# A change to a kernel

A Trainium2 kernel in raw Bass. Each change is traced through the code before it is run; then its result is given, and at the end why.

## The inputs

From the reference program:

~~~python
D_MODEL = 1024
BATCH = 1
SEQ = 256
DEPTH = 2
N_A_LAYERS = DEPTH // 2
N_B_LAYERS = DEPTH - N_A_LAYERS
D_FF = 2816
CHUNK = 128
GMLP_HALF = 2 * D_MODEL
GMLP_GROUPS = 16
GMLP_GROUP_DIM = GMLP_HALF // GMLP_GROUPS
N_HEADS = 8
QK_NOPE = 128
QK_ROPE = 64
V_DIM = 128
KV_RANK = 256
Q_RANK = 512
Q_BLOCK = 128
ROPE_THETA = 10000.0
RMS_EPS = 1e-6
LN_EPS = 1e-5
NEG_INF = -1e30
DEPTH_2 = 1
RET_HEADS = 4
RET_DK = 64
RET_DV = 128
RET_QK = RET_HEADS * RET_DK
RET_V = RET_HEADS * RET_DV
FOX_HEADS = 8
FOX_DH = 64
FOX_W = FOX_HEADS * FOX_DH
D_FF_2 = -(-8 * D_MODEL // (3 * 256)) * 256
ROPE_BASE = 10000.0
EPS = 1e-6
IN_SIZES = (RET_QK, RET_QK, RET_V, RET_V, FOX_W, FOX_W, FOX_W, FOX_HEADS, D_MODEL, D_MODEL)
IN_COLS = sum(IN_SIZES)
_drawn_inputs = setup_inputs
def setup_inputs(seed=0):
    out = dict(first_inputs(seed))
    for name, value in second_inputs(seed + 1).items():
        if name != "x":
            out[name + "_2"] = value
    return out
def setup_inputs(seed=0):
    import zlib
    import numpy as np
    out = dict(_drawn_inputs(seed))
    spreads = {}
    factors = {'ffn_post_g': 3.545,
     'mix_pre_g': 2.775,
     'gmlp_ln_g': 6.568,
     'gmlp_ln_b': 6.641,
     'gmlp_b_s': 4.179,
     'kv_norm_g': 4.416,
     'kv_a_norm_g': 4.601,
     'mla_q_norm_g': 8.0,
     'g_mix_2': 6.411,
     'g_ret_norm_2': 8.0,
     'g_fox_q_2': 8.0,
     'g_fox_k_2': 8.0,
     'g_ffn_2': 7.154}
    for name, (base, spread) in spreads.items():
        noise = np.random.default_rng([zlib.crc32(name.encode()), seed]).standard_normal(out[name].shape)
        drawn = base * np.exp(spread * noise) if base else spread * noise
        out[name] = __import__('jax').numpy.asarray(drawn.astype(out[name].dtype))
    for name, factor in factors.items():
        out[name] = (out[name] * factor).astype(out[name].dtype)
    return out
~~~

## The kernel

This version passes the check below. Parts that the changes do not touch are left out, as marked.

~~~python
from contextlib import ExitStack
import math
import numpy as np
import concourse.bass as bass
from concourse import mybir
ALU = mybir.AluOpType
ACT = mybir.ActivationFunctionType
AX_X = mybir.AxisListType.X
F32 = mybir.dt.float32
F32R = mybir.dt.float32r
I32 = mybir.dt.int32
P = 128
BANK = 512
SLOTS = 6
UNIT = 1024
# ... lines 16 to 36 left out
    half = rope // 2
# ... lines 38 to 47 left out
def build(nc, a, out):
    S, D = a["x"].shape[1:]
    TT = S // P
    KC = D // P
    F = a["ffn_w_gate"].shape[-1]
    FT = 256
    NF = F // FT
    HALF = a["gmlp_ln_g"].shape[-1]
    GROUPS = a["gmlp_w_s"].shape[1]
    GD = HALF // GROUPS
    R_KV = a["kv_a_norm_g"].shape[0]
    R_Q = a["mla_q_norm_g"].shape[1]
    ROPE = a["w_dkv"].shape[1] - R_KV
# ... lines 61 to 73 left out
    with ctx:
# ... lines 75 to 77 left out
        def sem(name):
            if name not in sems:
                sems[name] = ctx.enter_context(nc.semaphore(name))
            return sems[name]
# ... lines 82 to 84 left out
        kthi = sb("kthi", [P, 16, S], F32R)
        ktlo = sb("ktlo", [P, 16, S], F32R)
        hthi = sb("hthi", [P, 2, S], F32R)
        htlo = sb("htlo", [P, 2, S], F32R)
# ... lines 89 to 91 left out
        hid = sb("hid", [P, TT, FT])
        ident = sb("ident", [P, P])
        mask = sb("mask", [P, 3 * P])
        gcol = sb("gcol", [P, P])
        half_neg = sb("half_neg", [P, 40])
# ... lines 97 to 101 left out
        ps = ctx.enter_context(nc.psum_tensor("ps", [P, 8, BANK], F32))
        def view(at, *dims):
            n = math.prod(dims)
            v = arena[:, at:at + n]
            names = "abcd"[:len(dims)]
            if len(dims) == 1:
                return v
            return v.rearrange(f"p ({' '.join(names)}) -> p {' '.join(names)}", **dict(zip(names[1:], dims[1:])))
# ... lines 110 to 143 left out
        f_high_low = whi[:, 4, 0:16 * KC].rearrange("p (c n) -> p c n", n=16)
        cos2, sin2 = sb("cos2", [P, TT, RH]), sb("sin2", [P, TT, RH])
# ... lines 146 to 151 stand in the diff
        for names, ap in (
            (("ffn00", "ffn01", "ffn10", "ffn11"), a["ffn_pre_g"].rearrange("l f (c p) -> (l f c) p", p=P)),
            (("mix0", "mix1"), a["mix_pre_g"].rearrange("l (c p) -> (l c) p", p=P)),
# ... lines 155 to 170 left out
        def st(name, n=1):
            if name not in cols:
                cols[name] = (at[0], n)
                at[0] += n
                assert at[0] <= 400
            c, n = cols[name]
            return stat[:, c:c + n]
# ... lines 178 to 183 left out
        def pre(k, t):
            root(f"pre_{k}{t}", 1.0 / D, RMS_EPS)
        def post(k, t, by):
            root(f"post_{k}{t}", 1.0, RMS_EPS / by ** 2, signals=2, halves=2)
            square_scale[f"post_{k}{t}"] = 1.0 / math.sqrt(D) / by
        def after_ffn(k, following):
            post(k, 0, 0.5); post(k, 1, 0.5); pre(following, 0); pre(following, 1)
# ... lines 191 to 217 left out
        slot_used = [sem(f"slot_used{i}") for i in range(SLOTS)]
# ... lines 219 to 234 left out
        def _(sp):
            use = [0] * SLOTS
            def take(s):
                use[s] += 1
                return use[s] - 1
            def load(s, n, first, second):
                if not (isinstance(n, int) and n == 0):
                    sp.wait_ge(lo_done[s], n)
                for dst, src in (first, second):
                    sp.dma_start(dst, src).then_inc(raw_in[s], 16)
# ... lines 245 to 249 left out
            def rows(s, n, w, c):
                wc = w[:, bass.ds(c, 1), :].rearrange("p c n -> p (c n)")
                load(s, n, (raw[:, s, 0:512], wc[:, 0:512]), (raw[:, s, 512:1024], wc[:, 512:1024]))
            def chunked(w):
                return w.rearrange("(c p) n -> p c n", p=P)
            def ffn_first(w_gate, w_up):
# ... lines 256 to 261 stand in the diff
                    rows(4 + f, take(4 + f), down, f)
                for s in range(4):
                    gate_up(s, take(s), gate, up, FT)
                ahead, behind = [n - 1 for n in use[:4]], [n - 1 for n in use[4:]]
                parts = len(between) + 1
                for part in range(parts):
                    with sp.Fori(1 + part * (NF - 2) // parts, 1 + (part + 1) * (NF - 2) // parts) as j:
                        for s in range(4):
                            gate_up(s, j + ahead[s], gate, up, j * FT + FT)
                        for f in range(2):
                            rows(4 + f, j + behind[f], down, j * 2 + f)
                    if part < len(between):
# ... lines 274 to 283 stand in the diff
            def tile512(s, n, w, col):
                load(s, n, (pair(s)[:, 0, :], w[:, 2 * s, bass.ds(col, BANK)]),
                     (pair(s)[:, 1, :], w[:, 2 * s + 1, bass.ds(col, BANK)]))
            def wide(w, col0, tiles):
                base = list(use)
# ... lines 289 to 300 left out
            sp.dma_start(ident[:], a["c_ident"]).then_inc(sem("ident_in"), 16)
            r, n, ap = gain_rows[0]
            sp.dma_start(grow[r:r + n, :], ap).then_inc(sem("early_in"), 16)
            sp.dma_start(freq, a["c_freq"]).then_inc(sem("pos_in"), 16)
            with nc.allow_non_contiguous_dma(reason="256 positions"):
                sp.dma_start(pos_i[:], a["positions"][0].rearrange("(t p) -> p t", p=P)).then_inc(sem("pos_in"), 16)
            sp.dma_start(h[:, 0, :], tokens(0)).then_inc(sem("x_in0"), 16)
            ffn_first(a["ffn_w_gate"][0, 0], a["ffn_w_up"][0, 0])
            sp.dma_start(h[:, 1, :], tokens(1)).then_inc(sem("x_in1"), 16)
            posts = [0]
            def load_post(g):
                k = posts[0]
                if k >= 2:
                    sp.wait_ge(sem("h_new"), 4 * (k - 1))
                sp.dma_start(gpost[:, k % 2, :], g.partition_broadcast(P)).then_inc(sem(f"gpost_in{k % 2}"), 16)
                posts[0] += 1
            def load_ws(half):
                sp.wait_ge(sem("gcol_ready"), 2)
                sp.wait_ge(sem("rope_ready"), 1)
                g = slice(half * GROUPS // 2, (half + 1) * GROUPS // 2)
                sp.dma_start(ws_sb[:, g, :], a["gmlp_w_s"][0, g].rearrange("g t c -> t g c")).then_inc(sem("ws_in"), 16)
            def load_constants():
                sp.dma_start(mask[:], a["c_mask"]).then_inc(sem("mask_in"), 16)
                sp.dma_start(cos2[:], a["c_cos"].rearrange("(t p) d -> p t d", p=P)).then_inc(sem("rope2_in"), 16)
                sp.dma_start(sin2[:], a["c_sin"].rearrange("(t p) d -> p t d", p=P)).then_inc(sem("rope2_in"), 16)
                sp.dma_start(bfor[:], a["b_forget_2"][0].partition_broadcast(P)).then_inc(sem("bfor_in"), 16)
            def load_ln(dst, src, half):
                cut = slice(half * HALF // 2, (half + 1) * HALF // 2)
# ... lines 329 to 399 left out
            for t in range(TT):
                for half in range(2):
                    sp.wait_ge(sem("h_new"), 29 + 2 * t + half)
                    cut = slice(half * BANK, (half + 1) * BANK)
# ... lines 404 to 435 left out
        def _(act):
            use = [0] * SLOTS
            seen = {}
            own = [0]
            def count(name, by=1):
                seen[name] = seen.get(name, 0) + by
                return seen[name]
            def high(s, n, gain=None, width=None, each=None):
                act.wait_ge(raw_in[s], n * 32 + 32)
                if not (isinstance(n, int) and n == 0):
                    act.wait_ge(slot_used[s], n)
                if gain is not None:
                    for c in range(2):
                        cut, k = slice(c * BANK, c * BANK + (width or BANK)), gain_col[gain] + 2 * s + c
# ... lines 450 to 455 left out
            def take(s):
                use[s] += 1
                return use[s] - 1
            def highs(slots, gain=None, width=None):
                for s in slots:
                    high(s, take(s), gain, width)
            def following(gain=None, width=None):
                return lambda s: high(s, take(s), gain, width)
# ... lines 464 to 466 left out
            def tile0():
                act.wait_ge(sem("tile0_done"), count("tile0_done"))
            def ffn_first(name, pre):
                more = following(name)
                act.wait_ge(*rooted(pre + "0"))
                tile0()
                gated_tile(0, pre)
                for s in range(3):
                    more(s)
                act.wait_ge(*rooted(pre + "1"))
                act.wait_ge(slot_used[3], use[3])
                gated_tile(1, pre)
                more(3)
            def ffn_rest(name, pre, then=None):
                base, b = [n - 1 for n in use], seen.get("hid_full", 0)
                def turned_hidden(j):
                    act.wait_ge(sem("hid_full"), j + (b + 1))
# ... lines 484 to 491 stand in the diff
                        high(s, j + base[s], name)
                    act.wait_ge(slot_used[3], j + base[3])
                    for t in range(TT):
                        gated_tile(t, pre)
                    high(3, j + base[3], name)
                    for s in (4, 5):
                        high(s, j + base[s])
# ... lines 499 to 520 stand in the diff
                if sum_before[name]:
                    act.wait_ge(sem("sum_ready"), sum_before[name])
                nc.scalar.activation(sq_out[:, t, 0:src.shape[-1]] if part is None
                                     else sq_out[:, t, part * BANK:(part + 1) * BANK], src, ACT.Square,
                                     scale=square_scale.get(name, 1.0), accum_out=st("s_" + name)[:, part or 0:(part or 0) + 1]).then_inc(sem("sum_ready"), 1)
            def acc_squares(name, t, half):
                if half == 0:
                    act.wait_ge(sem("acc_half"), count("acc_half"))
                squares(ps[:, 2 * t + half, :], f"{name}{t}", t, half)
            def h_squares(name, t):
                count("h_new", 2)
                act.wait_ge(sem("h_new"), seen["h_new"])
                squares(h[:, t, :], f"{name}{t}", t, None)
            def flip_high(t, bank, at=0):
# ... lines 535 to 549 stand in the diff
                h_squares(pre, 1)
            def after_rows(post, pre, done, then):
                then(0)
                then(1)
                if not post:
                    count("tile0_done")
# ... lines 556 to 562 left out
                if post:
                    acc_squares(post, 1, 0)
                flip_high(0, 7, 4)
                if post:
# ... lines 567 to 572 stand in the diff
            def wide(pairs, gain, root, func, dst, then, opening, between=None):
                base = list(use)
                def tile(i, par, more, first=False):
# ... lines 576 to 586 left out
                    act.wait_ge(slot_used[3], i * 2 + (base[3] + par))
# ... lines 588 to 607 left out
            act.wait_ge(sem("x_in0"), 16)
# ... lines 609 to 612 left out
            highs([0, 1, 2, 3], "ffn00")
            act.wait_ge(sem("x_in1"), 16)
# ... lines 615 to 628 stand in the diff
                    nc.scalar.copy(wst[:, 4 * r:4 * r + 4, :].rearrange("p g t -> p (g t)"), ps[:, r, :]
                                   ).then_inc(sem("wst_ready"), 1)
            wide(4, "mix0", "pre_mix0", ACT.Gelu_apprx_tanh, lambda t, c: vu[:, t, bass.ds(c, BANK)], following(), True,
                 spatial_weights)
            highs([4, 5])
            for r in range(GROUPS // 2):
                act.wait_ge(sem("flip_full"), count("flip_full"))
                nc.scalar.copy(kthi[:, 2 * r:2 * r + 2, :].rearrange("p c n -> p (c n)"), ps[:, 6 + r % 2, :]
                               ).then_inc(sem("flip_high"), 1)
                if r >= 2 and r < 7:
# ... lines 639 to 648 stand in the diff
            def ckv_out(t):
                act.wait_ge(*rooted(f"pre_kv{t}"))
                nc.scalar.activation(ckv[:, t, :], ps[:, 4 + t, 0:R_KV + ROPE], ACT.Copy,
# ... lines 652 to 664 left out
            nc.scalar.copy(kthi[:, 8:10, :].rearrange("p c n -> p (c n)"), ps[:, 6, :]).then_inc(sem("flip_high"), 1)
            act.wait_ge(sem("krt_full"), 1)
            nc.scalar.copy(krt, ps[:, 7, 0:S]).then_inc(sem("krt_ready"), 1)
            act.wait_ge(*gate_up_done)
            for t in range(TT):
                gated_tile(t, "pre_kv")
# ... lines 671 to 674 left out
            for half in range(2):
                for b in range(2):
                    act.wait_ge(sem("knt_full"), 2 * half + b + 1)
                    nc.scalar.copy(knt[:, 4 * half + 2 * b:4 * half + 2 * b + 2, :].rearrange("p c n -> p (c n)"),
                                   ps[:, 4 + b, :]).then_inc(sem("knt_ready"), 1)
                if half == 0:
# ... lines 681 to 688 stand in the diff
                act.wait_ge(*rooted(f"pre_mix1{t}"))
# ... lines 690 to 709 left out
            def queries_out(half):
                act.wait_ge(slot_used[UQ[4 * half + 3]], q_uses[half])
# ... lines 712 to 738 left out
            def outputs_high(i):
                act.wait_ge(sem("flip_full"), count("flip_full"))
                nc.scalar.copy(kthi[:, i:i + 2, :].rearrange("p c n -> p (c n)"), ps[:, 7, :]
                               ).then_inc(sem("flip_high"), 1)
            def between_heads(i):
# ... lines 744 to 750 left out
                if i == H - 1:
                    highs(WO[6:8])
            exponentials("mla", MLA_SCALE, p_sb, pt_sb, lambda i, t: st(f"mla_sum{i % 2}", TT)[:, t:t + 1], between_heads)
# ... lines 754 to 763 stand in the diff
                           ).then_inc(hi_done[4], 1)
            take(4)
            f_done = latest(4)
# ... lines 767 to 770 left out
            def mix2_half(n, t):
                if t:
                    act.wait_ge(*latest(3))
# ... lines 774 to 778 left out
            mix2_out(0, 0, ACT.Silu).then_inc(sem("mix_read"), 1)
# ... lines 780 to 782 left out
            act.wait_ge(*latest(3))
            mix2_out(0, 1, ACT.Silu).then_inc(sem("mix_read"), 1)
            more(3)
            for n in range(1, 4):
# ... lines 787 to 793 left out
                act.wait_ge(*latest(3))
# ... lines 795 to 844 left out
                               ).then_inc(sem("flip_high"), 1)
# ... lines 846 to 887 left out
            count("tile0_done")
            flip_high(0, 4)
            flip_high(0, 5, 4)
            flip_high(1, 6)
            flip_high(1, 7, 4)
# ... lines 893 to 900 stand in the diff
            use = [0] * SLOTS
            seen = {}
            own = [0]
            def count(name, by=1):
                seen[name] = seen.get(name, 0) + by
                return seen[name]
# ... lines 907 to 911 left out
            def f32(x):
                return x.bitcast(F32)
            def low(s, n, gain=None, width=None, each=None):
                dve.wait_ge(hi_done[s], n + 1)
                if gain is not None:
                    for c in range(2):
                        cut, k = slice(c * BANK, c * BANK + (width or BANK)), gain_col[gain] + 2 * s + c
# ... lines 919 to 928 left out
            def take(s):
                use[s] += 1
                return use[s] - 1
            def lows(slots, gain=None, width=None):
                for s in slots:
                    low(s, take(s), gain, width)
            def following(gain=None, width=None):
                return lambda s: low(s, take(s), gain, width)
            def gated_tile(t, pre, n):
                dve.wait_ge(sem("silu_done"), n)
                nc.vector.scalar_tensor_tensor(out=hid[:, t, :], in0=ps[:, 4 + t, FT:2 * FT], scalar=st(f"r_{pre}{t}"),
                                               in1=hid[:, t, :], op0=ALU.mult, op1=ALU.mult
                                               ).then_inc(sem("hid_ready"), 1)
            def ffn_first(name, pre):
                more = following(name)
                count("tile0_done")
                gated_tile(0, pre, count("silu_done"))
                for s in range(3):
                    more(s)
                gated_tile(1, pre, count("silu_done"))
                more(3)
            def ffn_rest(name, pre, then=None):
                base, b, b_ht = [n - 1 for n in use], seen["silu_done"] - 2, seen.get("ht_high", 0)
                def turned_hidden(j):
                    dve.wait_ge(sem("ht_high"), j + (b_ht + 1))
                    nc.vector.tensor_tensor(htlo[:].rearrange("p c n -> p (c n)"), ps[:, 6, :],
                                            f32(hthi[:]).rearrange("p c n -> p (c n)"), ALU.subtract
                                            ).then_inc(sem("ht_low"), 1)
# ... lines 957 to 964 stand in the diff
                        low(s, j + base[s], name)
                    for t in range(TT):
                        gated_tile(t, pre, j * 2 + (b + t + 1))
                    low(3, j + base[3], name)
                    for s in (4, 5):
                        low(s, j + base[s])
                    turned_hidden(j)
# ... lines 972 to 991 stand in the diff
                return slot_used[s], use[s]
            def acc_gained(post, k, t, half):
                dve.wait_ge(*sums(f"{post}{t}", half + 1))
                if t == 0 and half == 0:
                    dve.wait_ge(sem(f"gpost_in{k % 2}"), 16 * (k // 2 + 1))
                cut = slice(half * BANK, (half + 1) * BANK)
                mark(nc.vector.tensor_tensor(fg[:, t, cut], ps[:, 2 * t + half, :], gpost[:, k % 2, cut], ALU.mult))
            def renew(name, t):
                dve.wait_ge(*rooted(f"{name}{t}"))
                settle()
                for half in range(2):
                    cut = slice(half * BANK, (half + 1) * BANK)
                    nc.vector.scalar_tensor_tensor(out=h[:, t, cut], in0=fg[:, t, cut], scalar=st(f"r_{name}{t}"),
                                                   in1=h[:, t, cut], op0=ALU.mult, op1=ALU.add).then_inc(sem("h_new"), 1)
            def tile0():
                dve.wait_ge(sem("tile0_done"), count("tile0_done"))
            def flip_low(t, bank, at=0):
                dve.wait_ge(sem("flip_high"), count("flip_high"))
                cut = slice(t * P, (t + 1) * P)
                nc.vector.tensor_tensor(ktlo[:, at:at + 4, cut], ps[:, bank, :].rearrange("p (c n) -> p c n", c=4),
                                        f32(kthi[:, at:at + 4, cut]), ALU.subtract).then_inc(sem("kt_ready"), 1)
            def flip_low_pair(c, bank):
                dve.wait_ge(sem("flip_high"), count("flip_high"))
# ... lines 1015 to 1027 stand in the diff
                flip_low(1, 6)
                flip_low(1, 7, 4)
            def after_rows(post, k, done, then):
                def renewed(t):
                    if post:
                        renew(post, t)
                    else:
                        for half in range(2):
                            cut = slice(half * BANK, (half + 1) * BANK)
# ... lines 1037 to 1041 left out
                    count("tile0_done")
# ... lines 1043 to 1054 left out
                else:
                    dve.wait_ge(*done)
# ... lines 1057 to 1059 left out
            def wide(pairs, gain, then):
                base = list(use)
# ... lines 1062 to 1113 left out
            flip_low(0, 6)
            flip_low(0, 7, 4)
# ... lines 1116 to 1127 stand in the diff
            for k in range(2 * V_TILES):
                if k + 1 < 2 * V_TILES:
                    lows([0, 1, 2, 3], "mix0")
# ... lines 1131 to 1144 left out
                if V_TILES <= k < V_TILES + TT:
                    t = k - V_TILES
                    nc.vector.tensor_scalar(v_sb[:, t, :], v_sb[:, t, :], mv[:, t, 0:1], st("r_ln")[:, t:t + 1],
                                            ALU.subtract, ALU.mult).then_inc(sem("v_normed"), 1)
# ... lines 1149 to 1159 left out
            for r in range(GROUPS // 2):
# ... lines 1161 to 1163 left out
                if r == 0:
                    lows([4, 5])
                if r >= 2 and r < 7:
# ... lines 1167 to 1176 stand in the diff
            count("tile0_done")
            for s in range(3):
# ... lines 1179 to 1200 left out
                gated_tile(t, "pre_kv", count("silu_done"))
# ... lines 1202 to 1206 left out
            for half in range(2):
                dve.wait_ge(*v_done[half])
                nc.vector.tensor_copy(v_mla[:, :, half * 512:(half + 1) * 512], ps[:, 6:8, :]).then_inc(sem("v_read"), 1)
                if half == 0:
# ... lines 1211 to 1218 stand in the diff
            uq_low(1)
            count("tile0_done")
# ... lines 1221 to 1284 left out
                                                      op0=ALU.mult, op1=ALU.add)
            softmax("mla", MLA_SCALE, p_sb, mla_mask, between_heads)
# ... lines 1287 to 1296 stand in the diff
            nc.vector.tensor_tensor(f_raw, f_raw, gcol[:, k:k + KC].unsqueeze(2).to_broadcast([P, KC, 8]), ALU.mult
                                    ).then_inc(sem("f_gained"), 1)
# ... lines 1299 to 1301 left out
            count("tile0_done")
# ... lines 1303 to 1461 left out
            flip_low(1, 7, 4)
            lows(OUT2[4:6])
# ... lines 1464 to 1475 stand in the diff
        @block.tensor
        def _(pe):
            use = [0] * SLOTS
            seen = {}
            def count(name, by=1):
                seen[name] = seen.get(name, 0) + by
                return seen[name]
            def product(dst, lhs, rhs, first, last):
                nc.tensor.matmul(dst, lhs[0], rhs[0], start=first, stop=False)
                nc.tensor.matmul(dst, lhs[0], rhs[1], start=False, stop=False)
                return nc.tensor.matmul(dst, lhs[1], rhs[0], start=False, stop=last)
            def kt(c, t=None):
                cut = slice(0, S) if t is None else slice(t * P, t * P + P)
                return kthi[:, c, cut], ktlo[:, c, cut]
            def ht(c, t):
                return hthi[:, c, t * P:t * P + P], htlo[:, c, t * P:t * P + P]
            def slot(s, cut):
                return cut(whi[:, s, :]), cut(wlo[:, s, :])
            def made(s, n):
                pe.wait_ge(lo_done[s], n + 1)
            def take(s):
                use[s] += 1
                return use[s] - 1
# ... lines 1499 to 1508 left out
            def flip_h(k, t):
                def renewed(b):
                    if k:
                        pe.wait_ge(sem("h_new"), 4 * (k - 1) + 2 * t + b + 1)
                    elif b == 0:
                        pe.wait_ge(sem(f"x_in{t}"), 16)
                flip(t, lambda c, t: h[:, t, c * P:(c + 1) * P], ready=renewed)
# ... lines 1516 to 1524 left out
            def opening(k, n_of, width=BANK):
                base = seen["kt_ready"] - 2
                for t in range(TT):
# ... lines 1528 to 1539 left out
                    if t == 0:
                        ins.then_inc(sem("tile0_done"), 1)
# ... lines 1542 to 1548 left out
            def row_unit(slots, c, last):
# ... lines 1550 to 1553 left out
                ins.then_inc(slot_used[s], 1)
            def end_rows(slots, chunks, k):
                tail = range(chunks - 4, chunks)
                for t in range(TT):
                    for c in tail[:2]:
# ... lines 1559 to 1561 left out
                        if t:
                            ins.then_inc(slot_used[slots[c]], 1)
                    for half in range(2):
                        for c in tail[2:]:
# ... lines 1566 to 1570 left out
                            if t and half:
                                ins.then_inc(slot_used[slots[c]], 1)
                        if half == 0:
                            ins.then_inc(sem("acc_half"), 1)
                    if t == 0:
                        ins.then_inc(sem("tile0_done"), 1)
            def hid_turn(bank, t, at):
                for c in range(2):
                    ins = nc.tensor.transpose(ps[:, bank, at(c):at(c) + P], hid[:, t, c * P:(c + 1) * P], ident[:])
                return ins
            def ffn_first(k):
# ... lines 1582 to 1608 stand in the diff
                        made(s, j + base[s])
                        for c in range(2):
# ... lines 1611 to 1613 left out
                        if t:
                            ins.then_inc(slot_used[s], 1)
                    return ins
                pe.wait_ge(sem("hid_ready"), b + 1)
# ... lines 1618 to 1620 left out
                down(0, first=True)
                hid_flip(1)
                with pe.Fori(2, NF - 1) as j:
# ... lines 1624 to 1653 stand in the diff
                    pe.wait_ge(sem("wide_read"), i * 2 + (b + par + 1))
                    if first:
                        opening(k, lambda s: base[s])
# ... lines 1657 to 1672 left out
            flip_h(0, 0)
            pe.wait_ge(sem("gcol_ready"), 1)
            ffn_first(0)
# ... lines 1676 to 1683 stand in the diff
                    turn(r, lambda c: ws_sb[:, 4 * r + c, :]).then_inc(sem("wst_full"), 1)
# ... lines 1685 to 1693 left out
            def gmlp_out(r):
                pe.wait_ge(sem("kt_ready"), kt_base + r + 1)
                for c in (2 * r, 2 * r + 1):
# ... lines 1697 to 1700 left out
                    ins.then_inc(slot_used[s], 1)
# ... lines 1702 to 1717 left out
            pe.wait_ge(sem("kt_ready"), kt_base + GROUPS // 2)
# ... lines 1719 to 1726 stand in the diff
            pe.wait_ge(sem("ckv_ready"), TT)
# ... lines 1728 to 1741 left out
            pe.wait_ge(sem("hid_ready"), seen["hid_ready"] + TT)
            for half in range(2):
# ... lines 1744 to 1757 left out
                for t in range(TT):
                    for c, s in enumerate(units):
                        ins = product(ps[:, 6 + t, :], kt(8 + c, t),
                                      slot(s, lambda x: x.rearrange("p (h n) -> p h n", h=4)[:, :, P:2 * P]), c == 0, c == 1)
                        if t == TT - 1:
# ... lines 1763 to 1770 stand in the diff
            for t in range(TT):
                pe.wait_ge(sem("qlat_ready"), t + 1)
                flip(t, lambda c, t: qlat[:, t, c * P:(c + 1) * P], (6 + t,))
            pe.wait_ge(sem("kt_ready"), seen["kt_ready"])
# ... lines 1775 to 1784 left out
            def q_nope(half, b):
                units = UQ[4 * half:4 * half + 4]
                for e in range(2):
                    at_ = (2 * b + e) * QW
                    for c, s in enumerate(units):
                        ins = product(ps[:, NOPE_BANK[half][b], e * S:(e + 1) * S], slot(s, lambda x: x[:, at_:at_ + P]), kt(c),
                                      c == 0, c == 3)
                        if b and e:
                            ins.then_inc(slot_used[s], 1)
# ... lines 1794 to 1855 left out
            attention("mla", mla_scores, mla_output, p_sb, "mla_p_ready", pt_sb, mla_out)
# ... lines 1857 to 1864 stand in the diff
            def mix2_tile(n):
# ... lines 1866 to 1870 left out
            def mix2_half(n, t):
                pe.wait_ge(sem("mix_read"), 2 * (n - (2 if n < 7 else 1)) + t + 1)
                for s in range(4):
# ... lines 1874 to 1878 left out
                    if t:
                        ins.then_inc(slot_used[s], 1)
# ... lines 1881 to 1896 left out
            ins.then_inc(slot_used[4], 1)
# ... lines 1898 to 2036 left out
                    ins.then_inc(sem("tile0_done"), 1)
# ... lines 2038 to 2066 left out
~~~

## The check

Each version is built for the chip and then run in the instruction-level simulator with its race detector on. The run must end, and the outputs must be finite and agree with the reference within bounds. A version can fail by a data race, a semaphore race, a deadlock, NaN or inf, wrong values, a read of memory that it has not written, or a refusal by the build. The simulator fills memory that was never written with NaN and refuses most reads of bytes that still belong to an earlier tile.

## Change 1, to the kernel above

~~~diff
--- before.py
+++ after.py
@@ -146,6 +146,9 @@
         bfor = sb("bfor", [P, 8])
         logf, cum = view(o + 5888, 3, TT * 8), view(o + 5936, TT, 8)
         ncumt = view(o + 5632, S)[0:8]
+        def extra(k):
+            return view(1152 if k < 2 else 5248, 2, UNIT)
+        xhi, xlo = (x[:, 8:16, :].rearrange("p (f c) n -> p f (c n)", f=2) for x in (kthi, ktlo))
         gain_col = {}
         gain_rows = []
         row = 0
@@ -256,6 +259,7 @@
                 gate, up = chunked(w_gate), chunked(w_up)
                 for s in range(4):
                     gate_up(s, take(s), gate, up, 0)
+            ffns = [0]
             def ffn_rest(w_gate, w_up, w_down, between=(), following=None):
                 gate, up, down = chunked(w_gate), chunked(w_up), chunked(w_down)
                 for f in range(2):
@@ -274,10 +278,14 @@
                         between[part]()
                 for s in range(SLOTS):
                     use[s] += NF - 2
+                xraw = extra(ffns[0])
+                ffns[0] += 1
+                for f in range(2):
+                    for half in range(2):
+                        cut = slice(half * BANK, (half + 1) * BANK)
+                        sp.dma_start(xraw[:, f, cut], down[:, 2 * NF - 2 + f, cut]).then_inc(sem(f"x_in{f}"), 16)
                 if following:
                     following()
-                for f in range(2):
-                    rows(4 + f, take(4 + f), down, 2 * NF - 2 + f)
             def ffn(w_gate, w_up, w_down, between=(), following=None):
                 ffn_first(w_gate, w_up)
                 ffn_rest(w_gate, w_up, w_down, between, following)
@@ -484,8 +492,13 @@
                     nc.scalar.copy(hthi[:].rearrange("p c n -> p (c n)"), ps[:, 6, :]).then_inc(sem("ht_high"), 1)
                 def turned_tile(t):
                     act.wait_ge(sem("hid_full"), b + NF + t)
-                    nc.scalar.copy(hthi[:, :, t * P:(t + 1) * P], ps[:, 6 + t, 0:2 * P].rearrange("p (c n) -> p c n", c=2)
-                                   ).then_inc(sem("ht_high"), 1)
+                    cut = slice(t * P, (t + 1) * P)
+                    if t == 0:
+                        nc.scalar.copy(hthi[:, :, cut], ps[:, 6, 0:2 * P].rearrange("p (c n) -> p c n", c=2)
+                                       ).then_inc(sem("ht_high"), 1)
+                    for f in range(2 * t):
+                        act.wait_ge(*latest(4 + f))
+                        nc.scalar.copy(hthi[:, f, cut], ps[:, 7, f * P:(f + 1) * P]).then_inc(sem("ht_high"), 1)
                 turned_hidden(0)
                 with act.Fori(1, NF - 1) as j:
                     for s in range(3):
@@ -499,22 +512,26 @@
                     turned_hidden(j)
                 for s in range(SLOTS):
                     use[s] += NF - 2
+                n = count("ffns")
+                xraw = extra(n - 1)
+                for f in range(2):
+                    act.wait_ge(sem(f"x_in{f}"), 32 * n)
+                    nc.scalar.copy(xhi[:, f, :], xraw[:, f, :]).then_inc(sem("x_high"), 1)
                 tile0()
                 gated_tile(0, pre)
-                highs([4])
                 turned_tile(0)
-                highs([5])
                 last = slot_used[3], use[3]
                 if then:
                     for s in range(2):
                         then(s)
                 act.wait_ge(*last)
                 gated_tile(1, pre)
-                if then:
-                    for s in (2, 3):
-                        then(s)
-                turned_tile(1)
                 count("hid_full", NF + 1)
+                if not then:
+                    turned_tile(1)
+                    return None
+                then(2)
+                return lambda: turned_tile(1), lambda: then(3)
             def latest(s):
                 return slot_used[s], use[s]
             def squares(src, name, t, part):
@@ -535,15 +552,17 @@
                 act.wait_ge(sem("flip_full"), count("flip_full"))
                 nc.scalar.copy(kthi[:, at:at + 4, t * P:(t + 1) * P], ps[:, bank, :].rearrange("p (c n) -> p c n", c=4)
                                ).then_inc(sem("flip_high"), 1)
-            def after_ffn(post, pre, done):
+            def after_ffn(post, pre, rest):
                 acc_squares(post, 0, 0)
                 tile0()
                 acc_squares(post, 0, 1)
+                for later in rest:
+                    later()
                 acc_squares(post, 1, 0)
                 flip_high(0, 6)
-                act.wait_ge(*done)
+                flip_high(0, 7, 4)
+                act.wait_ge(sem("down_done"), count("down_done"))
                 acc_squares(post, 1, 1)
-                flip_high(0, 7, 4)
                 h_squares(pre, 0)
                 flip_high(1, 6)
                 flip_high(1, 7, 4)
@@ -567,6 +586,7 @@
                     act.wait_ge(*done)
                     acc_squares(post, 1, 1)
                 h_squares(pre, 0)
+                nc.scalar.activation(st("table"), half_neg[:, 0:1], ACT.Silu)
                 flip_high(1, 6)
                 flip_high(1, 7, 4)
                 h_squares(pre, 1)
@@ -615,14 +635,14 @@
             squares(h[:, 1, :], "pre_ffn001", 1, None)
             flip_high(1, 6)
             flip_high(1, 7, 4)
+            ffn_first("ffn00", "pre_ffn00")
             highs([4, 5])
-            ffn_first("ffn00", "pre_ffn00")
             act.wait_ge(sem("ang_ready"), 2)
             nc.scalar.activation(rcos[:], turns, ACT.Sin)
             nc.scalar.activation(rsin[:], red, ACT.Sin).then_inc(sem("rope_ready"), 1)
             act.wait_ge(sem("gcol_ready"), 2)
-            ffn_rest("ffn00", "pre_ffn00", following("mix0"))
-            after_ffn("post_ffn00", "pre_mix0", latest(5))
+            rest = ffn_rest("ffn00", "pre_ffn00", following("mix0"))
+            after_ffn("post_ffn00", "pre_mix0", rest)
             def spatial_weights():
                 for r in range(GROUPS // 4):
                     act.wait_ge(sem("wst_full"), r + 1)
@@ -639,10 +659,10 @@
                     highs(W_OUT[2 * r + 2:2 * r + 4])
             done = latest(W_OUT[-1])
             after_rows("post_mix0", "pre_ffn01", done, following("ffn01"))
+            ffn_first("ffn01", "pre_ffn01")
             highs([4, 5])
-            ffn_first("ffn01", "pre_ffn01")
-            ffn_rest("ffn01", "pre_ffn01", following("kv", R_KV + ROPE))
-            after_ffn("post_ffn01", "pre_kv", latest(5))
+            rest = ffn_rest("ffn01", "pre_ffn01", following("kv", R_KV + ROPE))
+            after_ffn("post_ffn01", "pre_kv", rest)
             more = following("ffn10")
             def ukv_high(i):
                 high(UKV[i], take(UKV[i]), width=UNIT, each=gain_col["kva"] + i % 2)
@@ -681,8 +701,8 @@
                     highs([4, 5])
             more(2)
             more(3)
-            ffn_rest("ffn10", "pre_kv", following("mix1"))
-            after_ffn("post_ffn10", "pre_mix1", latest(5))
+            rest = ffn_rest("ffn10", "pre_kv", following("mix1"))
+            after_ffn("post_ffn10", "pre_mix1", rest)
             def uq_high(i):
                 high(UQ[i], take(UQ[i]), width=768, each=gain_col["q"] + i % 4)
             def q_out(t):
@@ -754,10 +774,10 @@
             outputs_high(H - 2)
             done = latest(WO[-1])
             after_rows("post_mix1", "pre_ffn11", done, following("ffn11"))
+            ffn_first("ffn11", "pre_ffn11")
             highs([4, 5])
-            ffn_first("ffn11", "pre_ffn11")
-            ffn_rest("ffn11", "pre_ffn11", following("mix2"))
-            after_ffn("post_ffn11", "pre_mix2", latest(5))
+            rest = ffn_rest("ffn11", "pre_ffn11", following("mix2"))
+            after_ffn("post_ffn11", "pre_mix2", rest)
             act.wait_ge(sem("f_gained"), 1)
             act.wait_ge(*latest(4))
             nc.scalar.copy(f_high_low[:, :, 0:8], raw[:, 4, 0:8 * KC].rearrange("p (c n) -> p c n", c=KC)
@@ -893,8 +913,8 @@
             highs(OUT2[4:6])
             highs(OUT2[6:8])
             after_rows(None, "pre_ffn2", None, following("ffn2"))
+            ffn_first("ffn2", "pre_ffn2")
             highs([4, 5])
-            ffn_first("ffn2", "pre_ffn2")
             ffn_rest("ffn2", "pre_ffn2")
         @block.vector
         def _(dve):
@@ -957,8 +977,13 @@
                 def turned_tile(t):
                     dve.wait_ge(sem("ht_high"), b_ht + NF + t)
                     cut = slice(t * P, (t + 1) * P)
-                    nc.vector.tensor_tensor(htlo[:, :, cut], ps[:, 6 + t, 0:2 * P].rearrange("p (c n) -> p c n", c=2),
-                                            f32(hthi[:, :, cut]), ALU.subtract).then_inc(sem("ht_low"), 1)
+                    if t == 0:
+                        nc.vector.tensor_tensor(htlo[:, :, cut], ps[:, 6, 0:2 * P].rearrange("p (c n) -> p c n", c=2),
+                                                f32(hthi[:, :, cut]), ALU.subtract).then_inc(sem("ht_low"), 1)
+                    for f in range(2 * t):
+                        dve.wait_ge(sem("ht_high"), b_ht + NF + 1 + f)
+                        nc.vector.tensor_tensor(htlo[:, f, cut], ps[:, 7, f * P:(f + 1) * P], f32(hthi[:, f, cut]),
+                                                ALU.subtract).then_inc(sem("ht_low"), 1)
                 turned_hidden(0)
                 with dve.Fori(1, NF - 1) as j:
                     for s in range(3):
@@ -972,20 +997,25 @@
                 for s in range(SLOTS):
                     use[s] += NF - 2
                 count("silu_done", 2 * (NF - 2))
+                n = count("ffns")
+                xraw = extra(n - 1)
+                for f in range(2):
+                    dve.wait_ge(sem("x_high"), 2 * n - 1 + f)
+                    nc.vector.tensor_tensor(xlo[:, f, :], xraw[:, f, :], f32(xhi[:, f, :]), ALU.subtract
+                                            ).then_inc(sem("x_low"), 1)
                 count("tile0_done")
                 gated_tile(0, pre, count("silu_done"))
-                lows([4])
                 turned_tile(0)
-                lows([5])
                 if then:
                     for s in range(2):
                         then(s)
                 gated_tile(1, pre, count("silu_done"))
-                if then:
-                    for s in (2, 3):
-                        then(s)
-                turned_tile(1)
-                count("ht_high", NF + 1)
+                count("ht_high", NF + 2)
+                if not then:
+                    turned_tile(1)
+                    return None
+                then(2)
+                return lambda: turned_tile(1), lambda: then(3)
             def acc(t):
                 return ps[:, 2 * t:2 * t + 2, :].rearrange("p a b -> p (a b)")
             def latest(s):
@@ -1015,13 +1045,15 @@
                 nc.vector.tensor_tensor(ktlo[:, c:c + 2, :].rearrange("p c n -> p (c n)"), ps[:, bank, :],
                                         f32(kthi[:, c:c + 2, :]).rearrange("p c n -> p (c n)"), ALU.subtract
                                         ).then_inc(sem("kt_ready"), 1)
-            def after_ffn(post, k, done):
+            def after_ffn(post, k, rest):
                 count("tile0_done")
                 acc_gained(post, k, 0, 0)
+                rest[0]()
                 acc_gained(post, k, 0, 1)
                 renew(post, 0)
+                rest[1]()
+                acc_gained(post, k, 1, 0)
                 flip_low(0, 6)
-                acc_gained(post, k, 1, 0)
                 flip_low(0, 7, 4)
                 acc_gained(post, k, 1, 1)
                 renew(post, 1)
@@ -1116,12 +1148,12 @@
             lows([0, 1, 2, 3], "ffn00")
             flip_low(1, 6)
             flip_low(1, 7, 4)
+            ffn_first("ffn00", "pre_ffn00")
             lows([4, 5])
-            ffn_first("ffn00", "pre_ffn00")
             dve.wait_ge(sem("gcol_full"), 2)
             nc.vector.tensor_copy(gcol[:, early_rows:row], ps[:, 7, 0:row - early_rows]).then_inc(sem("gcol_ready"), 1)
-            ffn_rest("ffn00", "pre_ffn00", following("mix0"))
-            after_ffn("post_ffn00", 0, latest(5))
+            rest = ffn_rest("ffn00", "pre_ffn00", following("mix0"))
+            after_ffn("post_ffn00", 0, rest)
             count("tile0_done")
             mv = st("mv", 16).rearrange("p (k two) -> p k two", two=2)
             V_TILES = HALF // BANK
@@ -1167,10 +1199,10 @@
                     lows(W_OUT[2 * r + 2:2 * r + 4])
             done = latest(W_OUT[-1])
             after_rows("post_mix0", 1, done, following("ffn01"))
+            ffn_first("ffn01", "pre_ffn01")
             lows([4, 5])
-            ffn_first("ffn01", "pre_ffn01")
-            ffn_rest("ffn01", "pre_ffn01", following("kv", R_KV + ROPE))
-            after_ffn("post_ffn01", 2, latest(5))
+            rest = ffn_rest("ffn01", "pre_ffn01", following("kv", R_KV + ROPE))
+            after_ffn("post_ffn01", 2, rest)
             more = following("ffn10")
             def ukv_low(i):
                 low(UKV[i], take(UKV[i]), width=UNIT, each=gain_col["kva"] + i % 2)
@@ -1211,8 +1243,8 @@
                     lows([4, 5])
             more(2)
             more(3)
-            ffn_rest("ffn10", "pre_kv", following("mix1"))
-            after_ffn("post_ffn10", 3, latest(5))
+            rest = ffn_rest("ffn10", "pre_kv", following("mix1"))
+            after_ffn("post_ffn10", 3, rest)
             def uq_low(i):
                 low(UQ[i], take(UQ[i]), width=768, each=gain_col["q"] + i % 4)
             uq_low(0)
@@ -1287,10 +1319,10 @@
             flip_low_pair(H - 2, 7)
             done = latest(WO[-1])
             after_rows("post_mix1", 4, done, following("ffn11"))
+            ffn_first("ffn11", "pre_ffn11")
             lows([4, 5])
-            ffn_first("ffn11", "pre_ffn11")
-            ffn_rest("ffn11", "pre_ffn11", following("mix2"))
-            after_ffn("post_ffn11", 5, latest(5))
+            rest = ffn_rest("ffn11", "pre_ffn11", following("mix2"))
+            after_ffn("post_ffn11", 5, rest)
             dve.wait_ge(raw_in[4], 32 * use[4] + 32)
             f_raw = raw[:, 4, 0:8 * KC].rearrange("p (c n) -> p c n", c=KC)
             k = gain_col["mix2"]
@@ -1464,12 +1496,15 @@
             lows(OUT2[6:8])
             done = latest(OUT2[7])
             after_rows(None, None, done, following("ffn2"))
+            ffn_first("ffn2", "pre_ffn2")
             lows([4, 5])
-            ffn_first("ffn2", "pre_ffn2")
             ffn_rest("ffn2", "pre_ffn2")
-            for t, done in enumerate(((sem("tile0_done"), count("tile0_done")), latest(5))):
-                dve.wait_ge(*done)
+            for t, done in enumerate(((sem("tile0_done"), count("tile0_done")), (sem("down_done"), 5))):
                 for half in range(2):
+                    if half == 0:
+                        dve.wait_ge(sem("acc_half"), 2 * 7 + t + 1)
+                    else:
+                        dve.wait_ge(*done)
                     cut = slice(half * BANK, (half + 1) * BANK)
                     nc.vector.tensor_tensor(h[:, t, cut], ps[:, 2 * t + half, :], h[:, t, cut], ALU.add
                                             ).then_inc(sem("h_new"), 1)
@@ -1582,27 +1617,27 @@
                 opening(k, lambda s: use[s])
                 for s in range(4):
                     take(s)
-            def ffn_rest():
-                b, b_ht = seen.get("hid_ready", 0), seen.get("hid_full", 0)
+            def ffn_rest(following=None):
+                b, b_ht = seen.get("hid_ready", 0), seen.get("ht_low", 0)
                 base = [n - 1 for n in use[:4]] + use[4:]
                 def hid_flip(j):
                     pe.wait_ge(sem("hid_ready"), j * 2 + (b + 2))
                     for t in range(TT):
                         ins = hid_turn(6, t, lambda c: c * S + t * P)
                     ins.then_inc(sem("hid_full"), 1)
-                def down_half(f, t, half, last, first=False):
+                def down_half(f, t, half, first=False):
                     rhs = slot(4 + f, lambda x: x[:, half * BANK:(half + 1) * BANK])
-                    return product(ps[:, 2 * t + half, :], ht(f, t), rhs, first and f == 0, last and f == 1)
-                def down_chunk(f, t, last, first=False):
+                    return product(ps[:, 2 * t + half, :], ht(f, t), rhs, first and f == 0, False)
+                def down_chunk(f, t, first=False):
                     for half in range(2):
-                        ins = down_half(f, t, half, last, first)
+                        ins = down_half(f, t, half, first)
                     return ins
                 def down(j, first=False):
                     pe.wait_ge(sem("ht_low"), j + (b_ht + 1))
                     for f in range(2):
                         made(4 + f, j + base[4 + f])
                         for t in range(TT):
-                            ins = down_chunk(f, t, False, first)
+                            ins = down_chunk(f, t, first)
                         ins.then_inc(slot_used[4 + f], 1)
                 def gate_up(j, t):
                     for s in range(4):
@@ -1624,30 +1659,39 @@
                     tile_product(lambda s: j + base[s])
                     down(j - 1)
                     hid_flip(j)
-                last = NF - 1
+                last, n = NF - 1, count("ffns")
+                def last_half(t, half):
+                    cut = slice(half * BANK, (half + 1) * BANK)
+                    for f in range(2):
+                        if t and not half:
+                            pe.wait_ge(sem("ht_low"), b_ht + NF + 1 + f)
+                        ins = product(ps[:, 2 * t + half, :], ht(f, t), (xhi[:, f, cut], xlo[:, f, cut]), False, f == 1)
+                    return ins
                 gate_up(last, 0).then_inc(sem("tile0_done"), 1)
-                down(last - 1)
+                pe.wait_ge(sem("ht_low"), last + b_ht)
+                for f in range(2):
+                    made(4 + f, last - 1 + base[4 + f])
+                    down_chunk(f, 0)
                 pe.wait_ge(sem("hid_ready"), b + 2 * last + 1)
                 hid_turn(6, 0, lambda c: c * P).then_inc(sem("hid_full"), 1)
                 gate_up(last, 1)
                 pe.wait_ge(sem("ht_low"), b_ht + NF)
-                for f in range(2):
-                    made(4 + f, last + base[4 + f])
-                down_half(0, 0, 0, True)
-                down_half(1, 0, 0, True).then_inc(sem("acc_half"), 1)
+                pe.wait_ge(sem("x_low"), 2 * n)
+                last_half(0, 0).then_inc(sem("acc_half"), 1)
+                last_half(0, 1).then_inc(sem("tile0_done"), 1)
                 pe.wait_ge(sem("hid_ready"), b + 2 * NF)
                 hid_turn(7, 1, lambda c: c * P).then_inc(sem("hid_full"), 1)
-                down_half(0, 0, 1, True)
-                down_half(1, 0, 1, True).then_inc(sem("tile0_done"), 1)
-                pe.wait_ge(sem("ht_low"), b_ht + NF + 1)
-                down_half(0, 1, 0, True)
-                down_half(1, 1, 0, True).then_inc(sem("acc_half"), 1)
-                down_half(0, 1, 1, True).then_inc(slot_used[4], 1)
-                down_half(1, 1, 1, True).then_inc(slot_used[5], 1)
+                for f in range(2):
+                    down_chunk(f, 1).then_inc(slot_used[4 + f], 1)
+                last_half(1, 0).then_inc(sem("acc_half"), 1)
+                if following:
+                    flip_h(following, 0)
+                last_half(1, 1).then_inc(sem("down_done"), 1)
                 for s in range(SLOTS):
-                    use[s] += NF - 1 + (s >= 4)
+                    use[s] += NF - 1
                 count("hid_ready", 2 * NF)
                 count("hid_full", NF + 1)
+                count("ht_low", NF + 2)
             def wide(pairs, k=None, between=None):
                 base, b = list(use), seen.get("wide_read", 0)
                 def tile(i, par, first=False):
@@ -1676,8 +1720,7 @@
             pe.wait_ge(sem("late_in"), 16 * (len(gain_rows) - 1))
             late = row - early_rows
             nc.tensor.transpose(ps[:, 7, 0:late], grow_late[0:late, :], ident[0:late, 0:late]).then_inc(sem("gcol_full"), 1)
-            ffn_rest()
-            flip_h(1, 0)
+            ffn_rest(1)
             def spatial_weights():
                 pe.wait_ge(sem("ws_masked"), 1)
                 for r in range(GROUPS // 4):
@@ -1719,8 +1762,7 @@
             count("kt_ready", GROUPS // 2)
             end_rows(W_OUT, GROUPS, 2)
             ffn_first(2)
-            ffn_rest()
-            flip_h(3, 0)
+            ffn_rest(3)
             opening(3, lambda s: use[s], width=R_KV + ROPE)
             for s in range(4):
                 take(s)
@@ -1763,8 +1805,7 @@
                             ins.then_inc(slot_used[s], 1)
             pe.wait_ge(sem("knt_ready"), 4)
             pe.wait_ge(sem("v_read"), 2)
-            ffn_rest()
-            flip_h(4, 0)
+            ffn_rest(4)
             opening(4, lambda s: use[s])
             for s in range(4):
                 take(s)
@@ -1857,8 +1898,7 @@
             pe.wait_ge(sem("kt_ready"), count("kt_ready", H // 2))
             end_rows(WO, H, 5)
             ffn_first(5)
-            ffn_rest()
-            flip_h(6, 0)
+            ffn_rest(6)
             opening(6, lambda s: use[s])
             for s in range(4):
                 take(s)
~~~

### Trace

1. Hunks in order.
- Setup: `extra(k)` names arena columns 1152..3199 (k<2) or 5248..7295; `xhi`, `xlo` are views of chunks 8..15 of `kthi`, `ktlo`.
- SP: the last two down rows leave slots 4 and 5 and go to `xraw`, by four DMAs on `x_in0`, `x_in1`.
- ACT `ffn_rest`: copies `xraw` to `xhi` and increments `x_high`; tile 1's hidden copy is split per f and deferred.
- ACT `after_ffn`: waits `down_done`; a Silu on `st("table")` is added; `highs([4, 5])` moves after `ffn_first`.
- DVE: computes `xlo`, increments `x_low`; the deferral is mirrored; the last tail waits `acc_half` and `down_done`.
- PE: the last chunk reads `xhi`/`xlo`; `flip_h(following, 0)` moves inside `ffn_rest`.

2. Slot counts after the removed `rows(4 + f, take(4 + f), ...)`. SP takes one use of 4 and 5 before the loop and adds NF-2, so NF-1. ACT and DVE take one through `highs([4, 5])`/`lows([4, 5])` and add NF-2. PE adds `use[s] += NF - 1`, and its increments are NF-2 from `down(0)..down(NF-3)` plus one from `down_chunk(f, 1).then_inc(slot_used[4 + f], 1)`. The four sides agree.

3. Is `ht_high`/`ht_low` consistent? With F=2816 and FT=256, NF=11. `turned_hidden(0..9)` gives 10, tile 0 gives 1, tile 1 gives 2: 13 = NF+2. DVE waits b+11 for t=0, then b+11+1+f = b+12, b+13 for tile 1. PE waits `b_ht + NF` = 11, then 12 and 13, and counts NF+2. This closes. `hid_full` gets 10 + 2 = 12 = NF+1 less one? The flips are j=0..NF-2, which is 10, plus two single-tile turns: 12 = NF+1. It closes.

4. May tile 1 of `hthi` be overwritten early? ACT holds `act.wait_ge(*latest(4 + f))`. `latest` is evaluated in `rest[0]`, when `use[4]` still counts NF-1 uses, and PE posts that increment on `down_chunk(f, 1)`, the last old reader of that chunk and tile. DVE's write to `htlo` follows through `ht_high`. Bank 7 is refilled by PE's flip only after `last_half(1, 0)` has waited `ht_low` at b+13. It closes.

5. Can the new order deadlock? ACT needs `acc_half` from `last_half(0, 0)`, which needs `x_low` and `ht_low` at b+11; DVE provides both before any deferred piece. ACT's `rest[0]` needs `hid_turn(7, 1)`, after `gated_tile(1)`, which both engines issue before returning. DVE's `rest[0]` needs ACT's two copies; DVE's `rest[1]` needs ACT's `then(3)`, issued before `acc_squares(post, 1, 0)`. PE's `flip_h` needs `h_new` from `renew(post, 0)`, which DVE reaches without any wait on `last_half(1, 1)`. No cycle shows in the printed lines.

6. Tail constants. Five FFNs each post `down_done` once, and the tail waits 5. Four earlier FFNs give 8 `acc_half`; `end_rows` gives two each, printed for W_OUT and WO, and the OUT2 call lies in left-out lines. A third makes 14 = 2*7, matching `2 * 7 + t + 1`.

7. Who increments the semaphores on which the new `xraw` copy depends? ACT has `act.wait_ge(sem(f"x_in{f}"), 32 * n)` with n = 1 for the first FFN. SP posts 16 per half, two halves per f, so 32 per FFN. Is the name fresh? It is not. The prologue keeps `sp.dma_start(h[:, 0, :], tokens(0)).then_inc(sem("x_in0"), 16)` and the same for `x_in1`, and `sem(name)` returns the one stored object for a repeated name.

8. Values by hand for `x_in0`. After the token load: 16. First FFN: half 0 and half 1 are each to add 16, giving 48. The wait is for 32. So it is satisfied when 16 of those 32 increments have arrived. A middle FFN, n = 3: before it 16 + 64 = 80, after it 112, wait 96; again 16 short. Last, n = 5: before 144, after 176, wait 160. Every one of the five waits is short by the token load's 16, and `x_in1` behaves the same.

9. What may meet the wait? The two halves of row f are separate DMAs in flight together with no wait between them. The Trainium skill's DMA page says that the engines finish independently, that DMAs through one queue are not ordered, and that with two in-flight DMAs on one semaphore a threshold can pass on the other's increments before the first has landed. Thus half 0's 16, half 1's 16, or a mixture can release ACT. The copy `nc.scalar.copy(xhi[:, f, :], xraw[:, f, :])` reads both halves.

10. Does any other wait close this? ACT issues nothing between that wait and the copy that follows SP's DMAs. DVE takes `x_high` only, so its read of `xraw` inherits the gap. PE takes `x_low`. SP waits on neither. The four DMAs follow the loop on SP's queue, and loop progress does not show that they landed. Nothing printed closes it. Ordinary slots differ: `raw_in[s]` is waited for at `n * 32 + 32`, its full total.

11. The other uses of `x_in`: PE's `pe.wait_ge(sem(f"x_in{t}"), 16)` and ACT's waits for 16 belong to the prologue; the first FFN progress orders the new increments after them, since SP's loop needs `lo_done` from engines past those waits.

12. `xhi` over `kthi` 8..15: before FFN10, PE's `product(..., kt(8 + c, t), ...)` reads chunks 8 and 9 ahead of `ffn_rest`, and ACT's copy comes after loop trips that need PE's later `hid_full`. The flips of `flip_h` use chunks 0..7. For these it closes. The arena's other tenants at 1152 and 5248 are in left-out lines.

13. Weighing. Slots, hidden-tile counts and the deferred order hold. The fault is the reused name `x_in0`/`x_in1`: the wait for 32 has 48 coming, and unordered increments of two DMAs can meet it. This is met in the first FFN, at the wait, on every schedule as an ambiguity; the unordered read of `xraw` that follows is its consequence. The forecast is a semaphore race, with a data race on `xraw` as the nearest alternative label.

Verdict before the run: it fails with a semaphore race (chance of passing: 5 in 100).

### Result

The version failed with a semaphore race.

~~~text
SemaphoreRace: Activation (I-1881) waits for semaphore $127 x_in0 >= 32, which can be met by SP (I-361) (incremented it to 32) and also by SP (I-362) (incremented it to 48): on hardware the wait may pass after either.
~~~

## Trying a fix

Steps 7 and 8 found this: the token load leaves 16 on `x_in0`, I-361 raises it to 32 and I-362 to 48, yet Activation I-1881 waits for 32. The wait must include those 16; one threshold expression mends both names and all five uses.

~~~diff
--- before.py
+++ after.py
@@ -516,5 +516,5 @@
                 xraw = extra(n - 1)
                 for f in range(2):
-                    act.wait_ge(sem(f"x_in{f}"), 32 * n)
+                    act.wait_ge(sem(f"x_in{f}"), 32 * n + 16)
                     nc.scalar.copy(xhi[:, f, :], xraw[:, f, :]).then_inc(sem("x_high"), 1)
                 tile0()
~~~

The thresholds become 48, 80, 112, 144 and 176, each the whole posted total, so both halves have landed before either ACT or DVE reads `xraw`. Later increments follow slot hand-offs that come after the wait, and the prologue waits precede the new DMAs. No semaphore or space is added. What remains is a fault hidden by this one, likely an arena tenant or an order in left-out lines. Chance of passing: 82 in 100.

The patched version failed with a data race.

~~~text
PsumBankConflict: PSUM bank conflict (core 0): Activation READ(ps) and the earlier DVE READ(ps) both use PSUM bank 7, partitions 0-31, and nothing orders them: the earlier instruction is DVE instruction #182 and engine Activation is only synchronized with DVE instructions through #178. Two engines may not access one 2048-byte PSUM bank within the same 32-partition quadrant at the same time, reads included and whether or not their bytes overlap (here partitions 0-127 on DVE and 0-127 on Activation): the bank is one single-ported RAM per partition and the hardware does not arbitrate. On trn2 the NEFF runs to completion and NRT reports TRAINIUM_NC_ERROR_TYPE_PSUM_COLLISION (NRT_EXEC_COMPLETED_WITH_ERR, code 1004), a colliding read can return corrupted data and a colliding Activation or DVE write is mostly dropped; measured for every pairing of a PE write, an Activation read or write and a DVE read or write in one block, clean across quadrants and across banks. Order the two with a semaphore wait, or put them on different banks. (neuron-cc's scheduler fences such pairs, in a pass concour
~~~

### A second try, on top of the first

The first fault is gone; one it hid now shows. The message, cut at its end, names Activation reading PSUM bank 7 after DVE read #182, with DVE known only through #178. In `turned_tile(1)`, ACT copies chunk 0, then chunk 1 after slot 5's increment. DVE waits `b_ht + NF + 1` = b_ht+12 for chunk 0, which ACT's first copy meets, so DVE's first read may meet ACT's second. Slot 5 brings ACT no later DVE knowledge than `gated_tile(1)`, likely #178. Splitting the turned copy per f set this off; step 4 followed bytes, not banks. DVE must wait for both copies, b_ht+13. Having ACT wait on DVE would add a round trip. Tile 0's single copy has no such gap.

~~~diff
--- before.py
+++ after.py
@@ -982,5 +982,5 @@
                                                 f32(hthi[:, :, cut]), ALU.subtract).then_inc(sem("ht_low"), 1)
                     for f in range(2 * t):
-                        dve.wait_ge(sem("ht_high"), b_ht + NF + 1 + f)
+                        dve.wait_ge(sem("ht_high"), b_ht + NF + 2)
                         nc.vector.tensor_tensor(htlo[:, f, cut], ps[:, 7, f * P:(f + 1) * P], f32(hthi[:, f, cut]),
                                                 ALU.subtract).then_inc(sem("ht_low"), 1)
~~~

Both ACT reads of bank 7 now finish before either DVE read, and PE refills the bank only after both `ht_low` increments. ACT's second copy needs PE's `down_chunk(1, 1)`, which PE issues before it waits for tile 1's `ht_low`, so no cycle arises. The total of NF+2 is unchanged. The risk left is another hidden order, in the moved `flip_h` or in the arena columns whose tenants are left out. Chance of passing: 80 in 100.

The patched version passed the check.

The pass confirms both waits together under the simulator; the patched version was not run on a chip. Both cures are real. The second gives up DVE's first subtraction while ACT waits for slot 5 or makes its second copy. "DVE must wait for both copies" and "The wait must include those 16" are too strong: separate PSUM banks for the two pieces, and a fresh semaphore name, are other places to mend.

## Why change 1 failed

For a wait for at least a count of DMA increments, an increment left out of the count is safe only if it is ordered after the wait or after the increments that the wait counted. The Trainium skill's DMA page says that DMAs in flight finish in no fixed order, so neither holds between a row's two halves. Before the change these rows came through `raw_in[s]`, waited for at its full total, `n * 32 + 32`.

The second fault falls under the Trainium skill's PSUM page: two engines on one bank and quadrant at once collide, reads included, even on different columns. Before the change tile 1 had one ACT copy, and DVE's subtraction waited for it, so no ACT read of the bank was left to meet.

A chip could be harmed too: `nc.scalar.copy(xhi[:, f, :], xraw[:, f, :])` could read a half that has not landed, giving stale bytes in place of weights. No chip run shows it (not run).

The trace in hindsight. The forecast of a semaphore race was right, and steps 7 to 9 decided it. Step 1 misplaces one line: the diff adds the Silu on `st("table")` in `after_rows`, not in `after_ffn`. Step 12's arena tenants and step 6's third `end_rows` call rested on left-out lines; the patched version's pass shows that they met the check.

Step 4 followed bank 7 only up to its refill, and step 13 then held the hidden-tile counts and the deferred order to be sound. The counts do close, but DVE's read of the first piece was not ordered against ACT's read of the second in the same bank. The first failing run stopped before showing this; the run of the first try reported it.

To carry over. When added DMAs signal through a semaphore name built from a pattern, search for earlier increments on that name and add them to each wait's threshold. Then check that every increment the threshold leaves out is ordered after the wait or after the increments that it counts. When one PSUM access is split in pieces, check each piece against the other engines' reads and writes of the same bank and quadrants, not only of the same bytes.
